# FFN up-projection: a third seven-product block unit, new placement of the units in the weight plan, an ordering guard between units, and a wider norm scratch tile

A Trainium2 kernel in Tile, reviewed for correctness before it was run.

## The reference

~~~python
import jax
import jax.numpy as jnp
from jax import lax
import numpy as np
D_MODEL = 2048
BATCH = 1
SEQ = 256
DEPTH = 2
GRID_W = 64
POOL_WINDOWS = (2, 4, 8, 16)
POOL_GROUPS = 4
POOL_GROUP_W = D_MODEL // 16
POOL_W = POOL_GROUPS * POOL_GROUP_W
ATT_HEAD_DIM = 128
ATT_HEADS = (D_MODEL - POOL_W) // ATT_HEAD_DIM
ATT_KV_HEADS = 4
ATT_GROUP = ATT_HEADS // ATT_KV_HEADS
Q_W = ATT_HEADS * ATT_HEAD_DIM
KV_W = ATT_KV_HEADS * ATT_HEAD_DIM
Q_BLOCK = 128
ROPE_THETA = 10000.0
AB_IN_W = POOL_W + Q_W + 2 * KV_W
AB_OUT_W = POOL_W + Q_W
MLSTM_HEADS = 8
MLSTM_HEAD_DIM = D_MODEL // MLSTM_HEADS
MLSTM_W = MLSTM_HEADS * MLSTM_HEAD_DIM
MLSTM_CHUNK = 64
C_IN_W = 4 * MLSTM_W + 4 * MLSTM_HEADS
FORGET_BIAS = 3.0
D_FF = 5632
CONV_WIDTH = 3
NORM_EPS = 1e-6
kernel_name = "hybrid_pool_gqa_mlstm_convffn_encoder"
def rms_norm(x, g):
    xf = x.astype(jnp.float32)
    y = xf * lax.rsqrt(jnp.mean(xf * xf, axis=-1, keepdims=True) + NORM_EPS)
    return (y * g.astype(jnp.float32)).astype(x.dtype)
def axial_rope(seq_len):
    rows = seq_len // GRID_W
    row = jnp.repeat(jnp.arange(rows), GRID_W).astype(jnp.float32)
    col = jnp.tile(jnp.arange(GRID_W), rows).astype(jnp.float32)
    half = ATT_HEAD_DIM // 2
    inv = 1.0 / (ROPE_THETA ** (jnp.arange(0, half, 2, dtype=jnp.float32) / half))
    a_r = row[:, None] * inv[None, :]
    a_c = col[:, None] * inv[None, :]
    ang = jnp.concatenate([a_r, a_r, a_c, a_c], axis=-1)
    return jnp.cos(ang)[:, None, :], jnp.sin(ang)[:, None, :]
def apply_rope(x, cos, sin):
    xf = x.astype(jnp.float32)
    half = ATT_HEAD_DIM // 2
    quarter = ATT_HEAD_DIM // 4
    def rot(z):
        return jnp.concatenate([-z[..., quarter:], z[..., :quarter]], axis=-1)
    rotated = jnp.concatenate([rot(xf[..., :half]), rot(xf[..., half:])], axis=-1)
    return (xf * cos + rotated * sin).astype(x.dtype)
def multiscale_pool(u, pool_w, pool_scale):
    b, s, _ = u.shape
    uf = u.astype(jnp.float32).reshape(b, s, POOL_GROUPS, POOL_GROUP_W)
    cs = jnp.concatenate(
        [jnp.zeros((b, 1, POOL_GROUPS, POOL_GROUP_W), jnp.float32), jnp.cumsum(uf, axis=1)], axis=1
    )
    t = jnp.arange(s)
    means = []
    for gi, w in enumerate(POOL_WINDOWS):
        lo = jnp.clip(t - w // 2, 0, s)
        hi = jnp.clip(t + w // 2, 0, s)
        csg = cs[:, :, gi]
        window_sum = jnp.take(csg, hi, axis=1) - jnp.take(csg, lo, axis=1)
        means.append(window_sum / (hi - lo).astype(jnp.float32)[None, :, None])
    pooled = jnp.stack(means, axis=2) - uf
    y = jnp.einsum("bsgc,gcd->bsgd", pooled, pool_w.astype(jnp.float32))
    y = y.reshape(b, s, POOL_W) * pool_scale.astype(jnp.float32)
    return y.astype(u.dtype)
def blocked_gqa(q, k, v):
    b, s, _, _ = q.shape
    nb = s // Q_BLOCK
    scale = ATT_HEAD_DIM ** -0.5
    qb = q.reshape(b, nb, Q_BLOCK, ATT_KV_HEADS, ATT_GROUP, ATT_HEAD_DIM).transpose(1, 0, 2, 3, 4, 5)
    def one_block(q_blk):
        scores = jnp.einsum("bqkgd,bskd->bkgqs", q_blk, k).astype(jnp.float32) * scale
        probs = jax.nn.softmax(scores, axis=-1).astype(v.dtype)
        return jnp.einsum("bkgqs,bskd->bqkgd", probs, v)
    out = lax.map(one_block, qb)
    return out.transpose(1, 0, 2, 3, 4, 5).reshape(b, s, Q_W)
def mlstm_one_direction(q, k, v, i_pre, f_pre):
    b, h, s, d = q.shape
    L = MLSTM_CHUNK
    nc = s // L
    def chunks(z):
        return jnp.moveaxis(z.reshape((b, h, nc, L) + z.shape[3:]), 2, 0)
    logf = jax.nn.log_sigmoid(f_pre)
    mask = jnp.tril(jnp.ones((L, L), dtype=bool))
    def step(carry, inp):
        c_st, n_st, m_st = carry
        qc, kc, vc, ic, lfc = inp
        bcum = jnp.cumsum(lfc, axis=-1)
        dmat = bcum[..., :, None] - bcum[..., None, :] + ic[..., None, :]
        dmat = jnp.where(mask, dmat, -jnp.inf)
        m_inter = bcum + m_st[..., None]
        m_t = jnp.maximum(m_inter, jnp.max(dmat, axis=-1))
        w = jnp.exp(dmat - m_t[..., None])
        a_inter = jnp.exp(m_inter - m_t)
        scores = jnp.einsum("bhtd,bhsd->bhts", qc, kc) * w
        num = jnp.einsum("bhts,bhse->bhte", scores, vc) + a_inter[..., None] * jnp.einsum(
            "bhtd,bhde->bhte", qc, c_st
        )
        den = jnp.sum(scores, axis=-1) + a_inter * jnp.einsum("bhtd,bhd->bht", qc, n_st)
        h_out = num / jnp.maximum(jnp.abs(den), jnp.exp(-m_t))[..., None]
        b_last = bcum[..., -1]
        g_s = b_last[..., None] - bcum + ic
        m_next = jnp.maximum(b_last + m_st, jnp.max(g_s, axis=-1))
        decay = jnp.exp(b_last + m_st - m_next)
        ws = jnp.exp(g_s - m_next[..., None])
        c_new = decay[..., None, None] * c_st + jnp.einsum("bhs,bhsd,bhse->bhde", ws, kc, vc)
        n_new = decay[..., None] * n_st + jnp.einsum("bhs,bhsd->bhd", ws, kc)
        return (c_new, n_new, m_next), h_out
    init = (
        jnp.zeros((b, h, d, d), jnp.float32),
        jnp.zeros((b, h, d), jnp.float32),
        jnp.zeros((b, h), jnp.float32),
    )
    _, hs = lax.scan(step, init, (chunks(q), chunks(k), chunks(v), chunks(i_pre), chunks(logf)))
    return jnp.moveaxis(hs, 0, 2).reshape(b, h, s, d)
def mlstm_mixer(h, w_in, b_gate, h_norm, w_out):
    b, s, _ = h.shape
    proj = h @ w_in
    def heads(z):
        return z.reshape(b, s, MLSTM_HEADS, MLSTM_HEAD_DIM).transpose(0, 2, 1, 3).astype(jnp.float32)
    q = heads(proj[..., :MLSTM_W]) * (MLSTM_HEAD_DIM ** -0.5)
    k = heads(proj[..., MLSTM_W:2 * MLSTM_W])
    v = heads(proj[..., 2 * MLSTM_W:3 * MLSTM_W])
    o_gate = jax.nn.sigmoid(proj[..., 3 * MLSTM_W:4 * MLSTM_W].astype(jnp.float32))
    gates = proj[..., 4 * MLSTM_W:].astype(jnp.float32) + b_gate.astype(jnp.float32)
    gates = gates.reshape(b, s, 4, MLSTM_HEADS).transpose(2, 0, 3, 1)
    h_fw = mlstm_one_direction(q, k, v, gates[0], gates[1])
    def flip(z):
        return jnp.flip(z, axis=2)
    h_bw = flip(mlstm_one_direction(flip(q), flip(k), flip(v), flip(gates[2]), flip(gates[3])))
    hsum = (h_fw + h_bw).transpose(0, 2, 1, 3)
    hn = hsum * lax.rsqrt(jnp.mean(hsum * hsum, axis=-1, keepdims=True) + NORM_EPS)
    hn = hn * h_norm.astype(jnp.float32).reshape(MLSTM_HEADS, MLSTM_HEAD_DIM)
    y = (hn.reshape(b, s, MLSTM_W) * o_gate).astype(h.dtype)
    return y @ w_out
def conv_ffn(x, w_up, conv_w, conv_b, w_down):
    u = x @ w_up
    up = jnp.pad(u, ((0, 0), (1, 1), (0, 0)))
    c = conv_w.astype(u.dtype)
    u = c[0] * up[:, :-2] + c[1] * up[:, 1:-1] + c[2] * up[:, 2:] + conv_b.astype(u.dtype)
    gate, val = jnp.split(u, 2, axis=-1)
    return (jax.nn.silu(gate) * val) @ w_down
def setup_inputs(seed: int = 0) -> dict:
    key = jax.random.key(seed)
    ks = jax.random.split(key, 20)
    n_even = (DEPTH + 1) // 2
    n_odd = DEPTH // 2
    f32 = jnp.float32
    def dense(k, shape, fan_in):
        return jax.random.normal(k, shape, f32) * (fan_in ** -0.5)
    def gain(k, shape):
        return 1.0 + 0.02 * jax.random.normal(k, shape, f32)
    x = jax.random.normal(ks[0], (BATCH, SEQ, D_MODEL), f32)
    norm_mix = gain(ks[1], (DEPTH, D_MODEL))
    norm_ffn = gain(ks[2], (DEPTH, D_MODEL))
    w_in_ab = dense(ks[3], (n_even, D_MODEL, AB_IN_W), D_MODEL)
    pool_w = dense(ks[4], (n_even, POOL_GROUPS, POOL_GROUP_W, POOL_GROUP_W), POOL_GROUP_W)
    pool_scale = gain(ks[5], (n_even, POOL_W))
    q_norm = gain(ks[6], (n_even, ATT_HEAD_DIM))
    k_norm = gain(ks[7], (n_even, ATT_HEAD_DIM))
    w_out_ab = dense(ks[8], (n_even, AB_OUT_W, D_MODEL), AB_OUT_W)
    w_in_c = dense(ks[9], (n_odd, D_MODEL, C_IN_W), D_MODEL)
    gate_base = jnp.array([0.0, FORGET_BIAS, 0.0, FORGET_BIAS], f32)[None, :, None]
    b_gate_c = (gate_base + 0.1 * jax.random.normal(ks[10], (n_odd, 4, MLSTM_HEADS), f32)).reshape(
        n_odd, 4 * MLSTM_HEADS
    )
    h_norm_c = gain(ks[11], (n_odd, MLSTM_W))
    w_out_c = dense(ks[12], (n_odd, MLSTM_W, D_MODEL), MLSTM_W)
    w_up = dense(ks[13], (DEPTH, D_MODEL, 2 * D_FF), D_MODEL)
    conv_w = dense(ks[14], (DEPTH, CONV_WIDTH, 2 * D_FF), CONV_WIDTH)
    conv_b = 0.02 * jax.random.normal(ks[15], (DEPTH, 2 * D_FF), f32)
    w_down = dense(ks[16], (DEPTH, D_FF, D_MODEL), D_FF)
    return {
        "x": x,
        "norm_mix": norm_mix,
        "norm_ffn": norm_ffn,
        "w_in_ab": w_in_ab,
        "pool_w": pool_w,
        "pool_scale": pool_scale,
        "q_norm": q_norm,
        "k_norm": k_norm,
        "w_out_ab": w_out_ab,
        "w_in_c": w_in_c,
        "b_gate_c": b_gate_c,
        "h_norm_c": h_norm_c,
        "w_out_c": w_out_c,
        "w_up": w_up,
        "conv_w": conv_w,
        "conv_b": conv_b,
        "w_down": w_down,
    }
def reference(x, norm_mix, norm_ffn, w_in_ab, pool_w, pool_scale, q_norm, k_norm, w_out_ab,
              w_in_c, b_gate_c, h_norm_c, w_out_c, w_up, conv_w, conv_b, w_down):
    b, s, _ = x.shape
    cos, sin = axial_rope(s)
    for layer in range(DEPTH):
        h = rms_norm(x, norm_mix[layer])
        if layer % 2 == 0:
            e = layer // 2
            proj = h @ w_in_ab[e]
            u = proj[..., :POOL_W]
            q = proj[..., POOL_W:POOL_W + Q_W].reshape(b, s, ATT_HEADS, ATT_HEAD_DIM)
            k = proj[..., POOL_W + Q_W:POOL_W + Q_W + KV_W].reshape(b, s, ATT_KV_HEADS, ATT_HEAD_DIM)
            v = proj[..., POOL_W + Q_W + KV_W:].reshape(b, s, ATT_KV_HEADS, ATT_HEAD_DIM)
            q = apply_rope(rms_norm(q, q_norm[e]), cos, sin)
            k = apply_rope(rms_norm(k, k_norm[e]), cos, sin)
            pool_out = multiscale_pool(u, pool_w[e], pool_scale[e])
            att_out = blocked_gqa(q, k, v)
            mixed = jnp.concatenate([pool_out, att_out], axis=-1) @ w_out_ab[e]
        else:
            o = layer // 2
            mixed = mlstm_mixer(h, w_in_c[o], b_gate_c[o], h_norm_c[o], w_out_c[o])
        x = x + mixed
        x = x + conv_ffn(rms_norm(x, norm_ffn[layer]), w_up[layer], conv_w[layer], conv_b[layer], w_down[layer])
    return x
_drawn_inputs = setup_inputs
def setup_inputs(seed=0):
    import zlib
    import numpy as np
    out = dict(_drawn_inputs(seed))
    spreads = {}
    factors = {'pool_scale': 4.151,
     'q_norm': 8.0,
     'k_norm': 8.0,
     'h_norm_c': 23.05,
     'norm_ffn': 3.138,
     'conv_b': 3.208}
    for name, (base, spread) in spreads.items():
        noise = np.random.default_rng([zlib.crc32(name.encode()), seed]).standard_normal(out[name].shape)
        drawn = base * np.exp(spread * noise) if base else spread * noise
        out[name] = jnp.asarray(drawn.astype(out[name].dtype))
    for name, factor in factors.items():
        out[name] = (out[name] * factor).astype(out[name].dtype)
    return out
~~~

## The kernel before

This version passed the check below.

Parts that the change does not touch are left out, as marked.

~~~python
from contextlib import ExitStack
import numpy as np
import concourse.bass as bass
import concourse.tile as tile
from concourse import mybir
from concourse._compat import with_exitstack
F32 = mybir.dt.float32
F32R = mybir.dt.float32r
AF = mybir.ActivationFunctionType
ALU = mybir.AluOpType
AX = mybir.AxisListType
PSUM = bass.MemoryType.PSUM
P = 128
D = 2048
S = 256
KT = D // P
GRID_W = 64
THETA = 10000.0
EPS = 1e-6
HD = 128
HEADS = 12
KVH = 4
GROUP = HEADS // KVH
WINDOWS = (2, 4, 8, 16)
MH = 8
MD = 256
DFF = 5632
FT = DFF // P
FCH = [4, 8, 8, 8, 8, 8]
CH = 8
NEG = -1.0e30
NGATE = 96 + 8
WARM = 5
ATT_PARTS = [[4 + h for h in range(8)], [0, 1, 2, 3], [4 + h for h in range(8, 12)]]
ML_PARTS = [list(range(12)), list(range(12, 16))]
NG = 4 * KT
NB = D // 512
C_ID = 0
C_ONE = C_ID + P
C_CONV = C_ONE + P
C_PSC = C_CONV + 2 * 88 * 4
C_HN = C_PSC + 4
NC_ALL = C_HN + 16
A_QN = 0
A_COS = A_QN + 512
A_PW = A_COS + 512
A_INV = A_PW + 512
NC_ATT = A_INV + 1024
M_MSK = 0
M_BG = M_MSK + 512
NC_ML = M_BG + 1
class Stream:
# ... lines 53 to 63 left out
    def load(self, pieces=1):
# ... lines 65 to 69 left out
        w = self.home(i, True).tile([P, CH * P], F32, tag="w", name=f"w{i}")
# ... lines 71 to 74 left out
    def sums(self, i):
        if i in self.w and not self.w[i][4] and self.w[i][3] != "plain":
            w, kind = self.w[i][0], self.w[i][3]
            l, r = w[:, 0:512], w[:, 512:1024]
# ... lines 79 to 86 left out
    def split(self, then=None):
# ... lines 88 to 90 left out
        hl = self.home(i, False).tile([P, 2, CH * P], F32R, tag="hl", name=f"hl{i}")
# ... lines 92 to 111 left out
class Weave:
# ... lines 113 to 117 left out
    def wait(self, ready):
        while not ready():
            yield None
    def take(self, tag):
        yield from self.wait(lambda: self.free[tag])
        self.free[tag] -= 1
    def _run(self, e):
# ... lines 125 to 129 left out
        e[0] = self.t + (d or 0.0)
        return d is not None
    def tick(self, dt):
        self.t += dt
        for e in list(self.q):
            if e[0] <= self.t and self._run(e):
                break
    def until(self, done):
        while not done():
            ran = False
            for e in sorted(self.q, key=lambda e: e[0]):
                self.t = max(self.t, e[0])
                ran = self._run(e)
                if ran:
                    break
            assert ran, "no task can run"
@with_exitstack
def trunk(ctx: ExitStack, tc: tile.TileContext, gx, xT, xn, call, catt, cml, weights, out):
    nc = tc.nc
    v, a, g, pe = nc.vector, nc.scalar, nc.gpsimd, nc.tensor
    def pool(name, bufs, **kw):
        return ctx.enter_context(tc.tile_pool(name=name, bufs=bufs, **kw))
# ... lines 152 to 156 left out
    smp = pool("small", 2)
    sm1 = pool("small1", 1)
    dram = pool("nd", 2, space=bass.MemoryType.DRAM)
    mmp = pool("mm", 2, space=PSUM)
    psp = pool("ps", 4, space=PSUM)
    cst = cp.tile([P, NC_ALL], F32, tag="call", name="cst")
    gcol = cp.tile([P, NG], F32, tag="gcol", name="gcol")
    a_x = actp.tile([P, KT, S], F32, tag="B1", name="xT")
    x = xp.tile([P, 2, D], F32, tag="x", name="x")
    st = Stream(tc, wp, sp, weights, 5, 2)
    gx0 = actp.tile([P, NG + 2 * S], F32, tag="B0", name="gx0")
# ... lines 168 to 186 left out
    def rsqrt(ss, n, scale, name):
        t = smp.tile([P, n], F32, tag=f"rv{n}", name=f"rv_{name}")
        v.tensor_scalar(t, ss, scale, EPS, ALU.mult, ALU.add)
        y = smp.tile([P, n], F32, tag=f"ry{n}", name=f"ry_{name}")
        g.tensor_tensor(y, t, mhalf[:, :n], ALU.pow)
        e = smp.tile([P, n], F32, tag=f"re{n}", name=f"re_{name}")
# ... lines 193 to 197 left out
    mhalf = cp.tile([P, 8], F32, tag="mhalf", name="mhalf")
# ... lines 199 to 201 left out
    wps = psp.tile([P, 512], F32, tag="ps", name="wps")
    wact = smp.tile([P, 8], F32, tag="qss", name="wact")
# ... lines 204 to 206 left out
    class Norm:
        def __init__(self, n):
            self.n = n
            self.xx = actp.tile([P, KT, 2, S], F32R, tag="A", name=f"xx{n}")
            self.ss = smp.tile([P, 2, NB], F32, tag="nss", name=f"nss{n}")
            self.blocks, self.R, self.rcol = 0, None, None
        def at(self, k):
            wv.until(lambda: self.blocks > k // 4)
            return self.xx[:, k]
        def add(self, b):
            self.squares(b)
            wv.add(self.block(b), 3.0)
        def block(self, b):
            for k in (4 * b, 4 * b + 2):
                tr = psp.tile([P, 2, S], F32, tag="ps", name=f"xt{self.n}_{k}")
                for j in range(2):
                    for t in range(2):
                        c = (k + j) * P
                        pe.transpose(tr[:, j, t * P : t * P + P], x[:, t, c : c + P], ident)
                for j in range(2):
                    self.parts(k + j, tr[:, j])
                if k == 4 * b:
                    yield 0.5
            self.blocks += 1
        def parts(self, j, src):
            self.high(j, src, gain(self.n, j))
            self.low(j, src, gain(self.n, j))
        def high(self, j, src, gn):
            a.activation(self.xx[:, j, 0, :], src, AF.Copy, scale=gn)
        def low(self, j, src, gn):
            v.scalar_tensor_tensor(
                self.xx[:, j, 1, :], src, gn,
                self.xx[:, j, 0, :].bitcast(F32), ALU.mult, ALU.subtract)
        def squares(self, b):
            for t in range(2):
                sq = sm1.tile([P, 512], F32, tag="sq", name=f"sq{self.n}_{b}{t}")
                a.activation(sq, x[:, t, b * 512 : b * 512 + 512], AF.Square, accum_out=self.ss[:, t, b : b + 1])
        def finish(self):
            n = self.n
            yield from wv.wait(lambda: self.blocks == NB)
            s2 = smp.tile([P, 2], F32, tag="nsum", name=f"nsum{n}")
            v.tensor_reduce(s2, self.ss, AX.X, ALU.add)
            self.rcol = rsqrt(s2, 2, 1.0 / D, f"n{n}")
            yield 2.5
            if n % 2 == 0:
                rr = dram.tile([2, P], F32, tag="rr", name=f"rr{n}")
                g.dma_start(rr.rearrange("t p -> p t"), self.rcol)
                R = sm1.tile([P, S], F32, tag="R", name=f"R{n}")
                g.dma_start(R.rearrange("p (t q) -> p t q", t=2), rr.unsqueeze(0).to_broadcast([P, 2, P]))
                self.R = R
                return
            dg = sm1.tile([P, 2, P], F32, tag="dg", name=f"dg{n}")
            for t in range(2):
                v.tensor_scalar_mul(dg[:, t, :], ident, self.rcol[:, t : t + 1])
            yield 1.0
            pr = psp.tile([P, 512], F32, tag="ps", name=f"npr{n}")
            mm(pr[:, 0:S], ones, dg.rearrange("p a b -> p (a b)"), True, True)
            R = sm1.tile([P, S], F32, tag="R", name=f"R{n}")
            v.tensor_copy(R, pr[:, 0:S])
            self.R = R
    def stat_group(act, kts, name):
        ps = mmp.tile([P, 2, 2, S], F32, tag="mm", name=name)
        stat_part(ps, act, kts, True, True)
        return ps
    def stat_part(ps, act, kts, first, last):
        n = len(kts)
        hl = None
        for i, k in enumerate(kts):
            if i % 4 == 0:
                hl = st.next()
            src = act(k)
            c = (i % 4) * 2 * P
            for m in range(2):
                mm(ps[:, m].rearrange("p a b -> p (a b)"), hl[:, 0, c + m * P : c + m * P + P],
                   src.rearrange("p a b -> p (a b)"), first and i == 0, False)
            for m in range(2):
                mm(ps[:, m, 1, :], hl[:, 1, c + m * P : c + m * P + P], src[:, 0, :], False,
                   last and i == n - 1)
            wv.tick(0.645)
    def mov_part(ps, act, kts, first, last):
        n = len(kts)
        hl = None
        for i, k in enumerate(kts):
            if i % 2 == 0:
                hl = st.next()
            src, c = act(k), i % 2 * 512
            wh, wl = hl[:, 0, c : c + 512], hl[:, 1, c : c + 512]
            for t in range(2):
                xh, xl = (src[:, j, t * P : t * P + P] for j in range(2))
                mm(ps[:, t], xh, wh, first and i == 0, False)
                mm(ps[:, t], xh, wl, False, False)
                mm(ps[:, t], xl, wh, False, last and i == n - 1)
            wv.tick(1.29)
    def mov_group(act, name, width=512, before=None, after=None):
        ps = mmp.tile([P, 2, 512 if width > 256 else width], F32, tag="mm", name=name)
        per = CH * P // width
        hl = None
        for k in range(KT):
# ... lines 305 to 311 left out
            if before and k == 0:
                terms.sort(key=lambda e: e[1:])
            for t, i, j in terms:
                first, last = k == 0 and (width > 256 or t == 0), k == KT - 1 and (width > 256 or t == 1)
# ... lines 316 to 319 left out
    def gather(tp, ps, name):
        tb = tp.tile([P, 2, S], F32, tag="tb", name=f"tb_{name}")
# ... lines 322 to 330 left out
    def out_proj(cat, norm, name, parts, ready):
        pss = [mmp.tile([P, 2, 512], F32, tag="mm", name=f"op{name}_{i}") for i in range(2)]
# ... lines 333 to 336 left out
        for b in range(NB):
            if b >= 2:
                ps = mmp.tile([P, 2, 512], F32, tag="mm", name=f"op{name}_{b}")
# ... lines 340 to 344 left out
    def attention_layer(norm, nxt):
        with ExitStack() as es:
            def lp(name, bufs):
                return es.enter_context(tc.tile_pool(name=name, bufs=bufs, reuse_waits="tile"))
# ... lines 349 to 352 left out
            tab = kp.tile([P, 4, 2, P], F32, tag="tab", name="tab")
            def block(ps, ti, dst, name):
                rot = tp.tile([P, 2, 512], F32, tag="rot", name=f"rot_{name}")
                ss = smp.tile([P, 8], F32, tag="qss", name=f"qss_{name}")
                sq = sm1.tile([P, 512], F32, tag="sq", name=f"hsq_{name}")[:, :P]
# ... lines 358 to 361 left out
                for t in range(2):
                    t2 = t1p.tile([P, 512], F32, tag=f"qt2{t}", name=f"qt2_{name}{t}")
# ... lines 364 to 383 left out
                if name == "k":
                    yield from wv.wait(lambda: norm.blocks == NB)
                    fin = norm.finish()
                    yield next(fin)
# ... lines 388 to 393 left out
                for h2 in range(2):
                    if name != "k":
                        yield from wv.take("qt")
                    tr = psp.tile([P, 2, S], F32, tag="ps", name=f"tr_{name}{h2}")
# ... lines 398 to 410 left out
            def head(h, qt, hh, kt, vt, rq):
                yield from wv.take("pr")
                kv = h // GROUP
                sc = psp.tile([P, 2, S], F32, tag="ps", name=f"sc{h}")
# ... lines 415 to 420 left out
                mx = smp.tile([P, 2], F32, tag="mx", name=f"mx{h}")
# ... lines 422 to 424 left out
                pr = tp.tile([P, 2, S], F32, tag="pr", name=f"pr{h}")
                sm = smp.tile([P, 2], F32, tag="sm", name=f"sm{h}")
# ... lines 427 to 437 left out
                tr = psp.tile([P, 2, S], F32, tag="ps", name=f"ptr{h}")
# ... lines 439 to 441 left out
                pt = tp.tile([P, 2, 2, S], F32R, tag="pt", name=f"pt{h}")
                a.copy(pt[:, 0], tr)
                v.tensor_sub(pt[:, 1], tr, pt[:, 0].bitcast(F32))
                yield 3.5
                yield from wv.wait(lambda: "v" in done)
                wv.free["pt"] += 1
                ov = psp.tile([P, 2, S], F32, tag="ps", name=f"ov{h}")
# ... lines 449 to 475 left out
            def tables(k):
# ... lines 477 to 481 left out
                if k == 14:
                    for i in range(4):
                        gn = kc[:, A_QN + i * P : A_QN + (i + 1) * P]
                        tr = kc[:, A_COS + (i % 2) * 2 * P : A_COS + (i % 2 + 1) * 2 * P]
                        v.tensor_mul(tab[:, i], tr.rearrange("p (t d) -> p t d", t=2), bc(gn, 2))
            done = set()
            kt = kp.tile([P, 2, 4, S], F32R, tag="kt", name="kt")
            vt = kp.tile([P, 2, 2, 512], F32R, tag="vt", name="vt")
            def k_block(ps):
                yield from block(ps, 2, lambda h2: kt[:, :, 2 * h2 : 2 * h2 + 2, :], "k")
            def q_block(ps, qb, gap):
                yield from wv.wait(lambda: qb == 0 or f"q{qb - 1}" in done)
                qt = []
                def dst(i):
                    qt.append(tp.tile([P, 2, 2, S], F32R, tag="qt", name=f"qt{qb}{i}"))
                    return qt[i]
                rq = yield from block(ps, 0, dst, f"q{qb}")
                rs = smp.tile([P, 8], F32, tag="rs", name=f"rs{qb}")
# ... lines 500 to 504 left out
            def pool_group(ps, g2):
                if g2 == 0:
                    pw = tp.tile([P, 4, P], F32, tag="rot", name="pw")
                    a.dma_start(pw.rearrange("p g d -> p (g d)"), catt[:, A_PW : A_PW + 512])
                    inv = tp.tile([P, 4, S], F32, tag="rot", name="inv")
# ... lines 510 to 515 left out
                pad = tp.tile([P, 2, S + 16], F32, tag="q0", name=f"pad{g2}")
                for j in range(2):
# ... lines 518 to 525 left out
                    while n < w:
                        nx = t1p.tile([P, S + 16], F32, tag=(f"w{j}", f"qt2{j}")[n.bit_length() % 2],
# ... lines 528 to 536 left out
                py = psp.tile([P, 2, S], F32, tag="ps", name=f"py{g2}")
# ... lines 538 to 546 left out
            kc = tp.tile([P, A_PW], F32, tag="rot", name="katt")
# ... lines 548 to 559 left out
            catb.extend(actp.tile([P, 8, 2, S], F32R, tag=f"B{i}", name=f"cat{i}") for i in range(2))
# ... lines 561 to 566 left out
            vf = tp.tile([P, 2, 512], F32, tag="rot", name="vf")
# ... lines 568 to 578 left out
            for g2 in range(2):
                wv.add(pool_group(stat_group(xx, list(range(KT)), f"pool{g2}"), g2))
            need = [set(range(8)), {"pool0", "pool1"}, set(range(8, 12))]
            def ready(i):
                wv.until(lambda: need[i] <= done)
            out_proj(cat, nxt, "0", ATT_PARTS, ready)
    def mlstm_layer(norm, nxt):
        with ExitStack() as es:
            def lp(name, bufs):
                return es.enter_context(tc.tile_pool(name=name, bufs=bufs, reuse_waits="tile"))
            kp, tp, t1p = lp("ml_c", 1), lp("ml_t", 2), lp("ml_1", 1)
            kc = kp.tile([P, NC_ML], F32, tag="kc", name="kml")
            a.dma_start(kc, cml)
            catb = [actp.tile([P, 8, 2, S], F32R, tag=f"B{i}", name=f"mcat{i}") for i in range(2)]
# ... lines 593 to 596 left out
            gd = es.enter_context(tc.tile_pool(name="ml_d", bufs=1, space=bass.MemoryType.DRAM)).tile(
                [40, S], F32, tag="gd", name="gd")
            gate = []
            def gates(ps):
                gn = t1p.tile([P, 2, P], F32, tag="arg", name="gn")
# ... lines 602 to 607 left out
                tr = psp.tile([P, S], F32, tag="ps", name="gtr")[:NGATE]
                for t in range(2):
                    pe.transpose(tr[:, t * P : t * P + P], gn[:, t, :NGATE], ident)
                pre = kp.tile([NGATE, S], F32, tag="pre", name="pre")
                v.tensor_scalar_add(pre, tr, kc[:NGATE, M_BG : M_BG + 1])
                ra = t1p.tile([40, 4, S], F32, tag="og", name="rows_a")
                rb = t1p.tile([40, 4, S], F32, tag="at", name="rows_b")
# ... lines 615 to 631 left out
                gr = kp.tile([40, S], F32, tag="gr", name="gr")
# ... lines 633 to 635 left out
                cols = psp.tile([P, 2, 2, 40], F32, tag="ps", name="cols")
# ... lines 637 to 641 left out
                mc = kp.tile([P, 2, 8, 2, 2], F32, tag="mc", name="mc")
# ... lines 643 to 647 left out
            def scaled(ps, name, scale):
                u = gather(tp, ps, name)
                v.scalar_tensor_tensor(u, u, scale, bc(norm.R, 2), ALU.mult, ALU.mult)
                r = tp.tile([P, 2, 2, S], F32R, tag=name[0] + "hl", name=f"hl_{name}")
# ... lines 652 to 660 left out
            def head(h, q, kk, vt, hh):
                yield from wv.wait(lambda: gate)
                gr, mc = gate
                G = t1p.tile([P, 2, S], F32, tag="G", name=f"G{h}")
# ... lines 665 to 667 left out
                arg = t1p.tile([P, 6 * P], F32, tag="arg", name=f"arg{h}")
# ... lines 669 to 673 left out
                qk = psp.tile([P, 2, S], F32, tag="ps", name=f"qk{h}")
# ... lines 675 to 680 left out
                den = smp.tile([P, 4], F32, tag="den", name=f"den{h}")
# ... lines 682 to 684 left out
                r = smp.tile([P, 4], F32, tag="denr", name=f"denr{h}")
# ... lines 686 to 688 left out
                A = t1p.tile([P, 2, S], F32, tag="Amat", name=f"A{h}")
# ... lines 690 to 695 left out
                tr = psp.tile([P, 2, S], F32, tag="ps", name=f"atr{h}")
# ... lines 697 to 699 left out
                at = t1p.tile([P, 2, 2, S], F32R, tag="at", name=f"at{h}")
# ... lines 701 to 703 left out
                av = psp.tile([P, 2, MD], F32, tag="ps", name=f"av{h}")
# ... lines 705 to 711 left out
                ss = smp.tile([P, 2], F32, tag="hss", name=f"hss{h}")
                hn = tp.tile([P, 2, MD], F32, tag="hn", name=f"hn{h}")
# ... lines 714 to 719 left out
            def gated(ps, heads):
                og = t1p.tile([P, 2, len(heads) * MD], F32, tag="og", name=f"og{heads[0]}")
# ... lines 722 to 724 left out
                for i, h in enumerate(heads):
                    o = og[:, :, i * MD : i * MD + MD]
                    v.tensor_scalar_add(o, o, 1.0)
                    for t in range(2):
                        tc.keep_in_program_order(v.reciprocal(o[:, t], o[:, t]))
                        yield 2.5
                    yield from wv.wait(lambda: h in hns)
                    hn = hns[h]
                    tc.keep_in_program_order(v.tensor_mul(hn, hn, o))
                    yield 4.5
                    tr = psp.tile([P, 2, S], F32, tag="ps", name=f"htr{h}")
# ... lines 736 to 744 left out
                    done.add(h)
            hns, done = {}, set()
            wv.add(norm.finish(), 6.0)
            for hp in range(MH // 2):
                vf = t1p.tile([P, 2, 512], F32, tag="vf", name=f"mvf{hp}")
                for c, n in ((0, MD + 32), (MD, MD)) if hp == 0 else ((0, 512),):
                    ps = mov_group(xx, f"mv{hp}_{c}", n)
                    if hp + c == 0:
                        wv.until(lambda: norm.rcol is not None)
                        wv.add(gates(ps))
                    n = min(n, 512 if hp else MD)
                    for t in range(2):
                        a.activation(vf[:, t, c : c + n], ps[:, t, :n], AF.Copy, scale=norm.rcol[:, t : t + 1])
                vt = t1p.tile([P, 2, 2, 512], F32R, tag="vt", name=f"mvt{hp}")
                a.copy(vt[:, 0], vf)
                v.tensor_sub(vt[:, 1], vf, vt[:, 0].bitcast(F32))
                if hp == 0:
                    nrcol = kp.tile([P, 2], F32, tag="nrcol", name="nrcol")
# ... lines 763 to 769 left out
            def ready(i):
                wv.until(lambda: set(range(6 + 2 * i)) <= done)
            out_proj(cat, nxt, "1", ML_PARTS, ready)
    def ffn_layer(layer, norm, nxt):
        with ExitStack() as es:
            def lp(name, bufs):
                return es.enter_context(tc.tile_pool(name=name, bufs=bufs, reuse_waits="tile"))
# ... lines 777 to 783 left out
            def tail(u, f, gt, i):
                y = tp.tile([P, 2, S], F32, tag="y", name=f"y{layer}_{f}")
# ... lines 786 to 797 left out
            def up(f, gt, i):
                ps = mmp.tile([P, 2, 2, S], F32, tag="mm", name=f"up{layer}_{f}")
                for q in range(KT // 4):
                    stat_part(ps, xx, list(range(4 * q, 4 * q + 4)), q == 0, q == KT // 4 - 1)
                    if q < KT // 4 - 1:
                        yield
                wv.until(lambda: norm.R is not None)
                u = gather(tp, ps, f"up{layer}_{f}")
                v.tensor_mul(u, u, bc(norm.R, 2))
                tail(u, f, gt, i)
            def sums():
                vv = actp.tile([P, 2, KT // 2, S], F32, tag="B1", name=f"v{layer}")
                for h in range(2):
                    ks = slice(8 * h, 8 * h + 8)
                    tc.keep_in_program_order(
                        v.tensor_add(vv[:, 0], norm.xx[:, ks, 0, :].bitcast(F32), norm.xx[:, ks, 1, :].bitcast(F32)))
                    yield 5.0
                    q = vv[:, 0].rearrange("p (a k) (t c) -> p a k t c", k=2, t=2)
                    a11, a21, a12, a22 = (q[:, :, k, t, :] for k in range(2) for t in range(2))
                    raw = vv[:, 1].rearrange("p k s -> p (k s)").rearrange("p (j a c) -> p j a c", j=4, a=4)
                    s1, s2, s3, s4 = (raw[:, j] for j in range(4))
                    v.tensor_sub(s1, a21, a22)
                    v.tensor_add(s3, a11, a21)
                    yield 3.0
                    v.scalar_tensor_tensor(s2, s1, -1.0, a11, ALU.mult, ALU.subtract)
                    v.tensor_sub(s4, s3, a12)
                    v.tensor_sub(s4, s4, a22)
                    yield 4.0
                    for j in range(4):
                        hi, lo = (sx[:, j, 4 * h : 4 * h + 4, i, :] for i in range(2))
                        a.copy(hi, raw[:, j])
                        v.tensor_sub(lo, raw[:, j], hi.bitcast(F32))
                        yield 2.0
            def product(bank, act, w, c, first, last):
                (xh, xl), (wh, wl) = act, (w[:, j, c : c + 512] for j in range(2))
                mm(bank, xh, wh, first, False)
                mm(bank, xh, wl, False, False)
                mm(bank, xl, wh, False, last)
                wv.tick(0.68)
            def block_of(k, t):
                return [norm.xx[:, k, j, t * P : t * P + P] for j in range(2)]
            def sum_of(j, p):
                return [sx[:, j, p, i, :] for i in range(2)]
            def quads(fs, gt, i0, name):
                def bank(j):
                    return psp.tile([P, 512], F32, tag="ps", name=f"p{j}_{name}")
                def part(j):
                    return cp1.tile([P, 512], F32, tag=f"c{j}", name=f"c{j}_{name}")
                m = KT // 2
                r0, r1 = norm.rcol[:, 0:1], norm.rcol[:, 1:2]
                for p in range(m):
                    ends = p == 0, p == m - 1
                    hl = st.next()
                    if p == 0:
                        b1, b5 = bank(1), bank(5)
                    product(b1, block_of(2 * p, 0), hl, 0, *ends)
                    product(b5, sum_of(0, p), hl, 512, *ends)
                    yield
                    hl = st.next()
                    if p == 0:
                        b6, b4 = bank(6), bank(4)
                    product(b6, sum_of(1, p), hl, 0, *ends)
                    product(b4, block_of(2 * p + 1, 1), hl, 512, *ends)
                    if p == m - 1:
                        c12, c21, c22 = part(12), part(21), part(22)
                        a.activation(c12, b1, AF.Copy, scale=n0)
                        a.activation(c21, b1, AF.Copy, scale=r1)
                        a.activation(c22, b5, AF.Copy, scale=r1)
                        v.scalar_tensor_tensor(c12, b6, n0, c12, ALU.mult, ALU.add)
                    yield
                for p in range(m):
                    hl = st.next()
                    product(b5, sum_of(3, p), hl, 0, False, p == m - 1)
                    product(b6, sum_of(2, p), hl, 512, False, p == m - 1)
                    if p == m - 1:
                        v.scalar_tensor_tensor(c21, b6, r1, c21, ALU.mult, ALU.add)
                        v.tensor_add(c22, c22, c21)
                        v.scalar_tensor_tensor(c21, b4, r1, c21, ALU.mult, ALU.subtract)
                        v.scalar_tensor_tensor(c12, b5, n0, c12, ALU.mult, ALU.add)
                    yield
                    if p % 2:
                        hl = st.next()
                        for n in range(2):
                            product(b1, block_of(2 * (p - 1 + n) + 1, 0), hl, n * 512, False, p - 1 + n == m - 1)
                        if p == m - 1:
                            c11 = part(11)
                            a.activation(c11, b1, AF.Copy, scale=r0)
                            wv.add(finish(c12, c22, fs[2:], gt, i0 + 2, name), 3.0)
                            wv.add(finish(c11, c21, fs[:2], gt, i0, name), 5.0)
                        yield
            def finish(top, bottom, fs, gt, i0, name):
                for n, f in enumerate(fs):
                    tr = psp.tile([P, 2, S], F32, tag="ps", name=f"tr{layer}_{f}")
                    for j in range(2):
                        for t, src in enumerate((top, bottom)):
                            c = (2 * j + n) * P
                            pe.transpose(tr[:, j, t * P : t * P + P], src[:, c : c + P], ident)
                    u = tp.tile([P, 2, S], F32, tag="tb", name=f"tb_{layer}_{f}")
                    a.copy(u, tr)
                    tail(u, f, gt, i0 + n)
                    yield 2.5
            def down_end(gt, b, kts):
                parts = [(0, 0, 512), (1, 0, 512)]
                pss = [psp.tile([P, 512], F32, tag="ps", name=f"end{i}") for i in range(2)]
                n = len(kts)
                def terms(i, k, hl):
                    t, c0, c1 = parts[i]
                    ps = pss[i][:, : c1 - c0]
                    wh, wl = (hl[:, j, k % 2 * 512 + c0 : k % 2 * 512 + c1] for j in range(2))
                    xh, xl = (gt[:, k, j, t * P : t * P + P] for j in range(2))
                    mm(ps, xh, wh, k == kts[0], False)
                    mm(ps, xh, wl, False, False)
                    mm(ps, xl, wh, False, k == kts[-1])
                for k in kts[:-2]:
                    if k % 2 == 0:
                        hl = st.next()
                    for i in range(2):
                        terms(i, k, hl)
                hl = st.next()
                for i, (t, c0, c1) in enumerate(parts):
                    for k in kts[-2:]:
                        terms(i, k, hl)
                    xs = x[:, t, b * 512 + c0 : b * 512 + c1]
                    v.tensor_add(xs, xs, pss[i][:, : c1 - c0])
                    nc.sync.dma_start(out[:, t, b * 512 + c0 : b * 512 + c1], xs)
            def down(c, gt, b):
                kts = list(range(FCH[c]))
                last = c == len(FCH) - 1
                if last and nxt is None and b == NB - 1:
                    down_end(gt, b, kts)
                    return
                ps = mmp.tile([P, 2, 512], F32, tag="mm", name=f"dn{layer}_{c}_{b}")
                for k in range(0, len(kts), 2):
                    mov_part(ps, lambda k: gt[:, k], kts[k : k + 2], k == 0, k == len(kts) - 2)
                    if k < len(kts) - 2:
                        yield
                residual(ps, b)
                if last and nxt is None:
                    nc.sync.dma_start(out[:, :, b * 512 : b * 512 + 512], x[:, :, b * 512 : b * 512 + 512])
                elif last:
                    nxt.add(b)
                yield
            wv.add(norm.finish(), 4.0)
            sx = xsp.tile([P, 4, KT // 2, 2, P], F32R, tag="sx", name=f"sx{layer}")
            n0 = xsp.tile([P, 64], F32, tag="n0", name=f"n0_{layer}")[:, 0:1]
            def sums_ready():
                yield from wv.wait(lambda: norm.R is not None)
                v.tensor_scalar_mul(n0, norm.rcol[:, 0:1], -1.0)
                yield from sums()
            wv.add(sums_ready(), 14.0)
            st.la, st.sa, st.more = 7, 3, (lp(f"fw{layer}", 1), lp(f"fh{layer}", 1), st.at + len(_ffn_plan()))
            gts, run = {}, {}
            for step in _ffn_plan():
                kind, c = step[:2]
                if kind != "d" and c not in gts:
                    gts[c] = actp.tile([P, 8, 2, S], F32R, tag=f"B{c % 2}", name=f"g{layer}_{c}")
                key = step[:3]
                if key not in run:
                    f0 = sum(FCH[:c])
                    run[key] = (up(f0 + step[2], gts[c], step[2]) if kind == "n" else
                                down(c, gts[c], step[2]) if kind == "d" else
                                quads([f0 + 4 + j for j in range(4)], gts[c], 4, f"{layer}_{c}"))
                next(run[key], None)
            for e in run.values():
                assert next(e, None) is None
            st.la, st.sa, st.more = 5, 2, None
    norms = [Norm(0), None]
    norms[1] = Norm(1)
    attention_layer(norms[0], norms[1])
    norms.append(Norm(2))
    ffn_layer(0, norms[1], norms[2])
    norms.append(Norm(3))
    mlstm_layer(norms[2], norms[3])
    ffn_layer(1, norms[3], None)
def _stat(w, kts):
    k = len(kts)
    t = w.reshape(k, P, 2, P)[:, :, :, :]
    return t.reshape(k // 4, 4, P, 2, P).transpose(0, 2, 1, 3, 4).reshape(k // 4, P, CH * P)
def _mov(w):
    return w.reshape(-1, 2, P, 512).transpose(0, 2, 1, 3).reshape(-1, P, CH * P)
def _out_chunks(w, parts):
    t = w.reshape(KT, P, D)
    def some(kts, c):
        return _mov(t[kts][:, :, c : c + 512].reshape(len(kts) * P, 512))
    out = [some(kts, c) for kts in parts for c in (0, 512)]
    return np.concatenate(out + [some(sum(parts, []), c) for c in range(1024, D, 512)])
def _att_chunks(w_in, w_out):
    pool_w, q_w = 512, HEADS * HD
    cols = [pool_w + q_w, pool_w, pool_w + q_w + 512, pool_w + 512, pool_w + 1024]
    a = [_mov(w_in[:, c : c + 512]) for c in cols]
    a += [_stat(w_in[:, c : c + 256], range(KT)) for c in (0, 256)]
    return np.concatenate(a), _out_chunks(w_out, ATT_PARTS)
def _ml_chunks(w_in, w_out):
    a = []
    for hp in range(MH // 2):
        c = 2 * D + hp * 512
        a.append(_mov(w_in[:, c : c + 512]) if hp else _stat(w_in[:, c + MD : c + 512], range(KT)))
        for h in (2 * hp, 2 * hp + 1):
            for part in (0, 1):
                c = part * D + h * MD
                a.append(_stat(w_in[:, c : c + 256], range(KT)))
        wo = w_in[:, 3 * D + hp * 512 : 3 * D + hp * 512 + 512]
        a.append(_mov(wo))
    return np.concatenate(a), _out_chunks(w_out, ML_PARTS)
def _up_chunks(w):
    t = w.reshape(KT // 4, 4, P, 2, FT, P)
    return np.ascontiguousarray(t.transpose(4, 0, 2, 1, 3, 5)).reshape(FT * (KT // 4), P, CH * P)
def _down_chunks(w):
    out, k0 = [], 0
    for n in FCH:
        rows = w[k0 * P : (k0 + n) * P]
        out += [_mov(rows[:, c : c + 512]) for c in range(0, D, 512)]
        k0 += n
    return np.concatenate(out)
UNITS = {2: (1, 3), 4: (3, 5)}
def _ffn_plan():
    slots, begin = [], []
    for c, n in enumerate(FCH):
        begin.append(len(slots))
        whole = n - 4 * (c in UNITS)
        fill = [("n", c, i) for i in range(whole)]
        if c:
            per = whole // NB
            fill = sum(([*fill[per * b : per * b + per], ("d", c - 1, b)] for b in range(NB)), [])
        for e in fill:
            slots += [e] * (4 if e[0] == "n" else FCH[e[1]] // 2)
    begin.append(len(slots))
    here = [[] for _ in slots]
    m = KT // 2
    for c, (c0, c1) in UNITS.items():
        lo, hi = begin[c0] + 2, begin[c1] - 7
        one, two = 2 * m, m + m // 2
        step = (hi - lo - 3) / (one + two)
        for k in range(one + two):
            here[int(lo + k * step + (3 if k >= one else 0))].append(("s", c, 0))
    plan = []
    for e, extra in zip(slots, here):
        plan += [e] + extra
    for b in range(NB):
        plan += [("d", len(FCH) - 1, b)] * (FCH[-1] // 2)
    return plan
def _quad_chunks(w):
    one, two, three = [], [], []
    for c in UNITS:
        f = sum(FCH[:c]) + FCH[c] - 4
        t = w.reshape(KT // 2, 2, P, 2, FT, P)[:, :, :, :, f : f + 4]
        t = t.reshape(KT // 2, 2, P, 2, 2, 2, P).transpose(0, 1, 4, 2, 3, 5, 6).reshape(KT // 2, 2, 2, P, 512)
        b11, b12, b21, b22 = (t[:, k, n] for k in range(2) for n in range(2))
        def side(l, r):
            return np.concatenate([l, r], axis=2)
        one.append(np.stack([side(b11, b12), side(b22, b21)], axis=1))
        two.append(side(b22, b12))
        three.append(side(b21[0::2], b21[1::2]))
    return [np.ascontiguousarray(np.stack(e)) for e in (one, two, three)]
def _ffn_order(up, dn, one, two, three):
    pos, seq = {}, []
    m = KT // 2
    d0 = [sum(FCH[:c]) // 2 * NB for c in range(len(FCH))]
    for step in _ffn_plan():
        kind, c, i = step
        n = pos.get(step, 0)
        pos[step] = n + 1
        if kind == "n":
            seq.append(up[(sum(FCH[:c]) + i) * 4 + n])
        elif kind == "d":
            seq.append(dn[d0[c] + i * (FCH[c] // 2) + n])
        else:
            u = list(UNITS).index(c)
            if n < 2 * m:
                seq.append((("sum", "chain")[n % 2], one[u, n // 2, n % 2]))
            else:
# ... lines 1069 to 1071 left out
def _constants():
    rows = S // GRID_W
    row = np.repeat(np.arange(rows), GRID_W).astype(np.float32)
    col = np.tile(np.arange(GRID_W), rows).astype(np.float32)
# ... lines 1076 to 1080 left out
    sign = np.tile(np.repeat(np.array([-1.0, 1.0], np.float32), 32), 2)
# ... lines 1082 to 1093 left out
def kernel(**inputs):
    import concourse.bacc as _bacc
    from concourse.bass_utils import run_bass_kernel_spmd as _run
    f32 = np.float32
    i = {k: np.ascontiguousarray(val) for k, val in inputs.items()}
    cs, invc, masks = _constants()
    def per_part(vec):
# ... lines 1101 to 1135 left out
    for l in range(2):
        arrays[f"up{l}"] = _up_chunks(i["w_up"][l])
        arrays[f"dn{l}"] = _down_chunks(i["w_down"][l])
        for j, w in enumerate(_quad_chunks(i["w_up"][l])):
            arrays[f"q{j}{l}"] = w
    arrays = {k: np.ascontiguousarray(val) for k, val in arrays.items()}
    nc = _bacc.Bacc("TRN2", target_bir_lowering=False, num_devices=1)
    t = {k: nc.dram_tensor(f"in_{k}", val.shape, F32, kind="ExternalInput").ap() for k, val in arrays.items()}
    o = nc.dram_tensor("out", (P, 2, D), F32, kind="ExternalOutput").ap()
# ... lines 1145 to 1151 left out
    with tile.TileContext(nc, schedule_with_timeline_sim=True) as tc:
        trunk(tc, t["gx"], t["xT"], t["xn"], t["call"], t["catt"], t["cml"], weights, o)
    r = _run(nc, [{f"in_{k}": val for k, val in arrays.items()}], core_ids=[0])
    y = r.results[0]["out"]
    return np.ascontiguousarray(y.transpose(1, 0, 2)).reshape(1, S, D)
~~~

## The change

The FFN computes some groups of four up-projection columns with a seven-product block scheme instead of plain matmuls. The change gives chunk 5 such a unit as well, so three of the six chunks save an eighth of the matmul work on half their columns. It places each unit by explicit start and end offsets, which lets the three run closely one after another. A `late` set makes a unit wait until the previous unit's finishing tasks have been issued. The norm's diagonal scratch tile becomes 16 columns wider and is used through a view of its original shape.

~~~diff
--- before.py
+++ after.py
@@ -254,9 +254,10 @@
                 R = sm1.tile([P, S], F32, tag="R", name=f"R{n}")
                 g.dma_start(R.rearrange("p (t q) -> p t q", t=2), rr.unsqueeze(0).to_broadcast([P, 2, P]))
                 self.R = R
                 return
-            dg = sm1.tile([P, 2, P], F32, tag="dg", name=f"dg{n}")
+            dg = sm1.tile([P, 2 * P + 16], F32, tag="dg", name=f"dg{n}")[:, : 2 * P]
+            dg = dg.rearrange("p (t q) -> p t q", t=2)
             for t in range(2):
                 v.tensor_scalar_mul(dg[:, t, :], ident, self.rcol[:, t : t + 1])
             yield 1.0
             pr = psp.tile([P, 512], F32, tag="ps", name=f"npr{n}")
@@ -846,8 +847,11 @@
                 m = KT // 2
                 r0, r1 = norm.rcol[:, 0:1], norm.rcol[:, 1:2]
                 for p in range(m):
                     ends = p == 0, p == m - 1
+                    if p == 0:
+                        wv.until(lambda: not late)
+                        late.update((0, 2))
                     hl = st.next()
                     if p == 0:
                         b1, b5 = bank(1), bank(5)
                     product(b1, block_of(2 * p, 0), hl, 0, *ends)
@@ -895,8 +899,9 @@
                     u = tp.tile([P, 2, S], F32, tag="tb", name=f"tb_{layer}_{f}")
                     a.copy(u, tr)
                     tail(u, f, gt, i0 + n)
                     yield 2.5
+                late.discard((i0 - 4) % 4)
             def down_end(gt, b, kts):
                 parts = [(0, 0, 512), (1, 0, 512)]
                 pss = [psp.tile([P, 512], F32, tag="ps", name=f"end{i}") for i in range(2)]
                 n = len(kts)
@@ -945,9 +950,9 @@
                 v.tensor_scalar_mul(n0, norm.rcol[:, 0:1], -1.0)
                 yield from sums()
             wv.add(sums_ready(), 14.0)
             st.la, st.sa, st.more = 7, 3, (lp(f"fw{layer}", 1), lp(f"fh{layer}", 1), st.at + len(_ffn_plan()))
-            gts, run = {}, {}
+            gts, run, late = {}, {}, set()
             for step in _ffn_plan():
                 kind, c = step[:2]
                 if kind != "d" and c not in gts:
                     gts[c] = actp.tile([P, 8, 2, S], F32R, tag=f"B{c % 2}", name=f"g{layer}_{c}")
@@ -1008,9 +1013,9 @@
         rows = w[k0 * P : (k0 + n) * P]
         out += [_mov(rows[:, c : c + 512]) for c in range(0, D, 512)]
         k0 += n
     return np.concatenate(out)
-UNITS = {2: (1, 3), 4: (3, 5)}
+UNITS = {2: (1, 2, 2, 20), 4: (3, 0, 4, 20), 5: (4, 23, 5, 24)}
 def _ffn_plan():
     slots, begin = [], []
     for c, n in enumerate(FCH):
         begin.append(len(slots))
@@ -1023,10 +1028,10 @@
             slots += [e] * (4 if e[0] == "n" else FCH[e[1]] // 2)
     begin.append(len(slots))
     here = [[] for _ in slots]
     m = KT // 2
-    for c, (c0, c1) in UNITS.items():
-        lo, hi = begin[c0] + 2, begin[c1] - 7
+    for c, (c0, d0, c1, d1) in UNITS.items():
+        lo, hi = begin[c0] + d0, begin[c1] + d1
         one, two = 2 * m, m + m // 2
         step = (hi - lo - 3) / (one + two)
         for k in range(one + two):
             here[int(lo + k * step + (3 if k >= one else 0))].append(("s", c, 0))
~~~

## The check

The check is the build for the chip, then a run in the instruction-level simulator with its race detector on. The run must end, and the outputs must be finite and agree with the reference within bounds. The ways it can end:

A. it passes
B. a data race: two accesses to the same memory (SBUF, PSUM or DRAM) that nothing orders, a PSUM bank conflict among them
C. a semaphore race: a wait that different increments can meet, or an increment or clear that is not ordered with a wait and can change what the wait sees
D. deadlock or hang: instructions wait on each other for ever, whether the build finds the cycle, the simulator stops, or the run times out
E. NaN or inf turns up in an output or on the way
F. wrong values: finite, but they differ from the reference by more than the check allows
G. a read of memory that was never written or still holds another tile's data, or an access out of bounds
H. the build refuses the kernel: no space, an operand or instruction that the hardware rules do not allow, or a check of the builder such as low-precision accumulation
I. the chip stops the program with an error

## The review, before the run

**Plan arithmetic.** With `FCH = [4,8,8,8,8,8]` and three units, `begin` is 0, 16, 56, 88, 136, 168, 200. Each unit has 28 steps.
- Unit 2: lo 18, hi 76, last step at slot 74.
- Unit 4: lo 88, hi 156, last step at slot 153.
- Unit 5: lo 159, hi 192, step 30/28, last step at slot 190.

All indices are below 200 and the units do not overlap. `quads` yields 16 + 12 = 28 times, with one `st.next()` per step. The plan, the weight order and `st.more` all come from `_ffn_plan()`, so the stream stays aligned. `list(UNITS).index(c)` matches the stacking order in `_quad_chunks`. For chunk 5, `f` is 40..43 of 44.

**PSUM.** A unit holds `b1, b5, b6, b4`, which is all four `ps` slots. Any other `ps` tile first written inside that window would block. The candidates are the previous unit's `finish` transposes. They are forced out first by `wv.until(lambda: not late)`, which stands before `bank(1)`. `late.update((0, 2))` is matched by `(i0 - 4) % 4`, which gives 0 for `i0` = 4 and 2 for `i0` = 6. Natural time also suffices: slots 154–159 tick about 15.5, and both finishers end near 10.3. `npr` belongs to the norm's start, as before. The next norm's `xt` tiles and the `end` tiles come after slot 200.

Each product chain owns a whole bank, and only p == 0 sets the start flag. The Trainium skill's PSUM page says that flag clears a whole bank over the written quadrants, so no chain disturbs another.

**`c11/c12/c21/c22`.** The next unit's first write comes after the earlier transposes in program order, through the same guard.

**`gts` slots.** `gts[5]` (B1) is named at slot 159, while `down(3, 3)` still reads `gts[3]` until slot 167. Its first write is the tail after slot 171, so the slot can free. `gts[2]` and `gts[4]` already had this early naming. Unit 4 finishes after slot 153, and `gts[2]` is last read at slot 135.

**Read after write on `gts[5][4..7]`.** This is the place that deserves the least trust. No explicit wait stands between the finishers and `down(5, 0)`; only weave time orders them.
- The finishers are added after slot 190 with delays 3.0 and 5.0.
- Slot 191 ticks 2.58. Finisher one emits at about 3.2 and 5.8, finisher two at about 5.2 and 7.7.
- `down(5, 0)` begins after slot 199, at about 23.2.

The margin is about 15, more than the roughly 10 that the tail of plain column `("n", 5, 3)` has. `d(4, 0)` at slot 172 and `d(2, 0)` at slot 96 have ample room.

**`sx` sums.** Unit 2 still starts at slot 18, and its second step moves from slot 20 to 19, after that slot's tail. Every plan step up to the first write of `gts[1]`, which reuses the B1 slot of `vv`, is as before. p = 4 comes at slot 33, well after the second half of `sums()`.

**Stream pairs.** A "chain" chunk presumably uses the preceding "sum" chunk. Their index distance is now 2–4 and was 3–4, so a weight tile is held no longer. Chunks are still visited in ascending order. The body of `sums` is not shown.

**`norm.xx`, tag A.** The next norm first writes it after a chunk-5 `down`. The last reads of the old tile are at slots 190 and 195.

**`dg`.** The sliced and regrouped view has the old shape, and its two inner dimensions merge again for the matmul. Columns 256–271 are never read. The cost is 64 bytes per partition; the FFN layer looks tight against about 208 KiB (the skill's SBUF page), but not by that little as far as visible sizes show.

**Numerics.** Four more columns use a scheme already in two units, with the same three-term split; the error should hardly move.

Chances: A 86, B 1, C 1, D 4, E 1, F 3, G 2, H 2, I 0.

Forecast: A

## The result

The version passed the check. It also gave the right result on a Trainium2 chip.

## An earlier try

An earlier version of this change deadlocked:

~~~text
DeadlockException: Deadlock detected!
Tile g0_4_4560 (needed by I-5879, InstTensorCopy from kernel.py::797) is waiting for a slot of tag 'B0' of pool 'act' (bufs=1); all of that tag's slots are held by g0_2_2949.
Tile y0_35_5928 (needed by I-5929, InstActivation from kernel.py::789) is waiting for a slot of tag 'y' of pool 'ff0' (bufs=2); all of that tag's slots are held by y0_32_5900, y0_34_5870.
Tile tb_up0_24_6013 (needed by I-6014, InstTensorCopy from kernel.py::323) is waiting for a slot of tag 'tb' of pool 'ff0' (bufs=2); all of that tag's slots are held by tb_0_33_5956, tb_0_35_5926.
Tile w272_6266 (needed by I-6267, InstDMACopy from kernel.py::72) is waiting for a slot of tag 'w' of pool 'fw0' (bufs=1); all of that tag's slots are held by w265_6133.
Tile hl264_6201 (needed by I-6202, InstTensorCopy from kernel.py::93) is waiting for a slot of tag 'hl' of pool 'fh0' (bufs=1); all of that tag's slots are held by hl259_6101.
Tile dn0_2_2_6170 (needed by I-6176, InstMatmult from kernel.py::186) is waiting for a slot of tag 'mm' of pool 'mm' (bufs=2); all of that tag's slots are held by up0_24_5853, up0_25_6028.
[cut]
~~~

From that version to this one:

~~~diff
--- before.py
+++ after.py
@@ -842,18 +842,21 @@
             def quads(fs, gt, i0, name):
                 def bank(j):
                     return psp.tile([P, 512], F32, tag="ps", name=f"p{j}_{name}")
                 def part(j):
                     return cp1.tile([P, 512], F32, tag=f"c{j}", name=f"c{j}_{name}")
                 m = KT // 2
                 r0, r1 = norm.rcol[:, 0:1], norm.rcol[:, 1:2]
                 for p in range(m):
                     ends = p == 0, p == m - 1
+                    if p == 0:
+                        wv.until(lambda: not late)
+                        late.update((0, 2))
                     hl = st.next()
                     if p == 0:
                         b1, b5 = bank(1), bank(5)
                     product(b1, block_of(2 * p, 0), hl, 0, *ends)
                     product(b5, sum_of(0, p), hl, 512, *ends)
                     yield
                     hl = st.next()
                     if p == 0:
                         b6, b4 = bank(6), bank(4)
@@ -891,18 +894,19 @@
                     tr = psp.tile([P, 2, S], F32, tag="ps", name=f"tr{layer}_{f}")
                     for j in range(2):
                         for t, src in enumerate((top, bottom)):
                             c = (2 * j + n) * P
                             pe.transpose(tr[:, j, t * P : t * P + P], src[:, c : c + P], ident)
                     u = tp.tile([P, 2, S], F32, tag="tb", name=f"tb_{layer}_{f}")
                     a.copy(u, tr)
                     tail(u, f, gt, i0 + n)
                     yield 2.5
+                late.discard((i0 - 4) % 4)
             def down_end(gt, b, kts):
                 parts = [(0, 0, 512), (1, 0, 512)]
                 pss = [psp.tile([P, 512], F32, tag="ps", name=f"end{i}") for i in range(2)]
                 n = len(kts)
                 def terms(i, k, hl):
                     t, c0, c1 = parts[i]
                     ps = pss[i][:, : c1 - c0]
                     wh, wl = (hl[:, j, k % 2 * 512 + c0 : k % 2 * 512 + c1] for j in range(2))
                     xh, xl = (gt[:, k, j, t * P : t * P + P] for j in range(2))
@@ -941,19 +945,19 @@
             wv.add(norm.finish(), 4.0)
             sx = xsp.tile([P, 4, KT // 2, 2, P], F32R, tag="sx", name=f"sx{layer}")
             n0 = xsp.tile([P, 64], F32, tag="n0", name=f"n0_{layer}")[:, 0:1]
             def sums_ready():
                 yield from wv.wait(lambda: norm.R is not None)
                 v.tensor_scalar_mul(n0, norm.rcol[:, 0:1], -1.0)
                 yield from sums()
             wv.add(sums_ready(), 14.0)
             st.la, st.sa, st.more = 7, 3, (lp(f"fw{layer}", 1), lp(f"fh{layer}", 1), st.at + len(_ffn_plan()))
-            gts, run = {}, {}
+            gts, run, late = {}, {}, set()
             for step in _ffn_plan():
                 kind, c = step[:2]
                 if kind != "d" and c not in gts:
                     gts[c] = actp.tile([P, 8, 2, S], F32R, tag=f"B{c % 2}", name=f"g{layer}_{c}")
                 key = step[:3]
                 if key not in run:
                     f0 = sum(FCH[:c])
                     run[key] = (up(f0 + step[2], gts[c], step[2]) if kind == "n" else
                                 down(c, gts[c], step[2]) if kind == "d" else
@@ -1004,34 +1008,35 @@
     t = w.reshape(KT // 4, 4, P, 2, FT, P)
     return np.ascontiguousarray(t.transpose(4, 0, 2, 1, 3, 5)).reshape(FT * (KT // 4), P, CH * P)
 def _down_chunks(w):
     out, k0 = [], 0
     for n in FCH:
         rows = w[k0 * P : (k0 + n) * P]
         out += [_mov(rows[:, c : c + 512]) for c in range(0, D, 512)]
         k0 += n
     return np.concatenate(out)
-UNITS = {2: (18, 64), 4: (68, 112), 5: (116, 160)}
+UNITS = {2: (1, 2, 2, 20), 4: (3, 0, 4, 20), 5: (4, 23, 5, 24)}
 def _ffn_plan():
     slots, begin = [], []
     for c, n in enumerate(FCH):
         begin.append(len(slots))
         whole = n - 4 * (c in UNITS)
         fill = [("n", c, i) for i in range(whole)]
         if c:
             per = whole // NB
             fill = sum(([*fill[per * b : per * b + per], ("d", c - 1, b)] for b in range(NB)), [])
         for e in fill:
             slots += [e] * (4 if e[0] == "n" else FCH[e[1]] // 2)
     begin.append(len(slots))
     here = [[] for _ in slots]
     m = KT // 2
-    for c, (lo, hi) in UNITS.items():
+    for c, (c0, d0, c1, d1) in UNITS.items():
+        lo, hi = begin[c0] + d0, begin[c1] + d1
         one, two = 2 * m, m + m // 2
         step = (hi - lo - 3) / (one + two)
         for k in range(one + two):
             here[int(lo + k * step + (3 if k >= one else 0))].append(("s", c, 0))
     plan = []
     for e, extra in zip(slots, here):
         plan += [e] + extra
     for b in range(NB):
         plan += [("d", len(FCH) - 1, b)] * (FCH[-1] // 2)
~~~

## Which parts matter

Each of these was run through the same check:

- the change without its part at lines 258 to 258 (from `dg = sm1.tile([P, 2, P], F32, tag="dg", name=f"dg{n}")`) of the kernel before: passed the check
- the change without its part at lines 850 to 850 (from `hl = st.next()`) of the kernel before: passed the check
- the change without its part at lines 899 to 899 (from `def down_end(gt, b, kts):`) of the kernel before: was refused by the build ("AssertionError: no task can run /   line 972, in trunk: ffn_layer(0, norms[1], norms[2]) /   line 964, in ffn_layer: next(run[key], None)")

## Why

**The tag `B0` slot of `g{layer}_{c}` decided the earlier try.** There the units stood at fixed slots, `UNITS = {2: (18, 64), 4: (68, 112), 5: (116, 160)}`. With three units, `begin` is 0, 16, 56, 88, 136, 168, 200.
- Unit 4's last step then falls after slot 110, because int(68 + 27·41/28 + 3) = 110. Its `finish` tails write chunk 4's tile `g0_4` soon afterwards.
- `g0_2` holds the same slot. In chunk 3 its readers `down(2, b)` sit at slots 96–99, 108–111, 120–123 and 132–135.
- In code order, the waiter (the write of `g0_4`, I-5879) therefore comes before the holder's last reads. The first matmul of `dn0_2_2` is I-6176, later still.

The tool text closes the ring:
- The `g0_4` write waits for `g0_2`.
- `g0_2` needs `dn0_2_2` and `dn0_2_3`; `dn0_2_2` waits for `mm`, held by `up0_24` and `up0_25`.
- `up0_24` cannot be gathered, because `tb` is held by `tb_0_33` and `tb_0_35`.
- `tb_0_35` waits on `y0_35`, which needs a `y` slot held by `y0_32` and `y0_34`. Those are presumably consumed by the blocked writes; the body of `tail` is left out.

**The new placement breaks the ring.** `4: (3, 0, 4, 20)` gives lo 88 and hi 156, so the last step falls after slot 153. The first write of `g0_4` is then the tail of plain column `("n", 4, 0)`, at slot 139. The last read of `g0_2` is issued at slot 135, so its release no longer depends on anything behind the `g0_4` write. Unit 5 (`5: (4, 23, 5, 24)`) ends at slot 190; the first write of `g0_5` is at slot 171, and `down(3, 3)` ends at slot 167.

The run without the wait at the head of `quads` supports this. It keeps the new placement and has no guard, and it passed. The `discard` left in it acts on an empty set. The new `UNITS` is then the only effective difference from the failing try.

**The guard.** A unit holds all four `ps` slots as `b1`, `b5`, `b6`, `b4`, while the previous unit's finishers still need `ps` for `tr`. `wv.until(lambda: not late)` issues those finishers first. At this spacing weave time suffices without it: six slots, about 15.5, lie between units 4 and 5, against roughly 10 for the finishers.

A closer spacing without the guard could tie `c12` to `tr` and `tr` to `b1`. That was not run.

**The guard's bookkeeping.** `late.update((0, 2))` is matched by `late.discard((i0 - 4) % 4)`, since `i0` is 4 and 6 in the two finishers. Without the discard, the set stays full after unit 2. Unit 4's first step is the next place that waits, the queue runs dry, and the build stops with `AssertionError: no task can run`. So once the wait is present, the discard is required.

**Weights and sums.** Each unit has 28 steps and 28 yields. The plan and the weight order both come from `_ffn_plan()`. The passing output supports the alignment.

**The wider `dg`.** The run with the old shape passed, so the extra 16 columns are not needed for correctness. Nothing shown says what they are for.

**Not settled.** No run shows how far the offsets can move before the ring returns. The error margin against the reference is not printed.

## On a chip

A simulator pass is not itself a run on a chip, even with a race detector that looks for PSUM bank conflicts; the Trainium skill's PSUM page says that two engines meeting in one bank and quadrant raise an error and spoil data. Here the stated result settles it for the run made: the version gave the right result on a Trainium2 chip.

## The review in hindsight

The forecast was right. The step that bears most directly on the earlier try's fault was "Unit 4 finishes after slot 153, and `gts[2]` is last read at slot 135", because that is the order the earlier try had reversed. The remark "Natural time also suffices" about the `ps` banks was borne out by the run without the wait.

The pairing of `late.update((0, 2))` with `(i0 - 4) % 4` was also checked, and the run without the discard shows that it carries weight.

The weight given to the checks is open to question. The review named the read of `gts[5][4..7]` by `down(5, 0)` as the place that deserves the least trust. The slot shared by `gts[2]` and `gts[4]` got two short sentences, although an early write there closes a ring through `mm`, `tb` and `y`. Following the holder's remaining readers through the tags they need would have shown that a placement can fail there. The review also set the last read of `gts[2]` against unit 4's end, not against the first write of `gts[4]`, which is the plain column's tail at slot 139.

## What to carry to other kernels

When work is moved in a hand-built issue order, find for each single-slot tag the first write of the new tile and the last read of the old one, and count both in slots. If the write comes first in code order, check whether the remaining reads need any other tag that the blocked work holds; small shared tags such as `y`, `tb` and `mm` can close the ring. A guard that waits for a set to empty needs a matching removal for every member added, on every path; without the removal the build here had no task to run.
